# A change to a kernel

A Trainium2 kernel in raw Bass. Each change is traced through the code before it is run; then its result is given, and at the end why.

## The inputs

From the reference program:

~~~python
D_MODEL = 1024
BATCH = 1
SEQ = 512
DEPTH = 4
N_MIXERS = 3
N_NSA = (DEPTH + 2) // 3
N_SGU = (DEPTH + 1) // 3
N_POOL = DEPTH // 3
RMS_EPS = 1e-6
LN_EPS = 1e-5
NEG_INF = -1e30
FORCE_SCORE = 1e9
NSA_HEADS = 16
NSA_KV_GROUPS = 4
NSA_HPG = NSA_HEADS // NSA_KV_GROUPS
NSA_HEAD_DIM = D_MODEL // NSA_HEADS
CMP_BLOCK = 32
CMP_STRIDE = 16
CMP_HIDDEN = 4 * NSA_HEAD_DIM
SEL_BLOCK = 64
SEL_TOPN = 16
WINDOW = 512
NSA_QBLOCK = 64
NSA_IN = NSA_HEADS * NSA_HEAD_DIM + 6 * NSA_KV_GROUPS * NSA_HEAD_DIM + 3 * NSA_HEADS
ROPE_THETA = 500000.0
ROPE_DIM = NSA_HEAD_DIM // 4
SGU_GROUPS = 8
SGU_WIDTH = D_MODEL
SGU_GROUP_DIM = SGU_WIDTH // SGU_GROUPS
SGU_CHUNK = 128
POOL_WINDOWS = (2, 4, 8, 16)
POOL_GROUPS = len(POOL_WINDOWS)
POOL_WIDTH = D_MODEL
POOL_GROUP_DIM = POOL_WIDTH // POOL_GROUPS
FFN_HIDDEN = -(-8 * D_MODEL // (3 * 256)) * 256
kernel_name = 'hybrid_nsa_gmlp_pool_swiglu_trunk'
~~~

The reference program's inputs, by name, type and shape:

~~~text
x: float32 [1, 512, 1024]
positions: int32 [1, 512]
mix_norm: float32 [4, 1024]
ffn_norm: float32 [4, 1024]
final_norm: float32 [1024]
nsa_w_in: float32 [2, 1024, 2608]
nsa_cmp_pos_k: float32 [2, 32, 64]
nsa_cmp_k_w1: float32 [2, 2048, 256]
nsa_cmp_k_w2: float32 [2, 256, 64]
nsa_cmp_pos_v: float32 [2, 32, 64]
nsa_cmp_v_w1: float32 [2, 2048, 256]
nsa_cmp_v_w2: float32 [2, 256, 64]
nsa_w_out: float32 [2, 1024, 1024]
sgu_w_in: float32 [1, 1024, 2048]
sgu_ln_g: float32 [1, 1024]
sgu_ln_b: float32 [1, 1024]
sgu_w_s: float32 [1, 8, 128, 128]
sgu_b_s: float32 [1, 8, 128]
sgu_w_out: float32 [1, 1024, 1024]
pool_w_in: float32 [1, 1024, 1024]
pool_w_grp: float32 [1, 4, 256, 256]
pool_scale: float32 [1, 1024]
pool_w_out: float32 [1, 1024, 1024]
ffn_w_gate_up: float32 [4, 1024, 5632]
ffn_w_down: float32 [4, 2816, 1024]
~~~

## The kernel

This version passes the check below. Parts that the changes do not touch are left out, as marked.

~~~python
from contextlib import ExitStack
import numpy as np
import concourse.bass as bass
from concourse import mybir
F32 = mybir.dt.float32
F32R = mybir.dt.float32r
BF16 = mybir.dt.bfloat16
I32 = mybir.dt.int32
ALU = mybir.AluOpType
ACT = mybir.ActivationFunctionType
AX = mybir.AxisListType
P = 128
S = 512
D = 1024
MT = D // P
TT = S // P
HEADS, GROUPS, DH = 16, 4, 64
NCMP = 32
HIDDEN_TILES = 22
PARTS = (8, 8, 6)
BW = 1024
RING = 4
# ... lines 23 to 29 stand in the diff
MIXERS = (("nsa", 0), ("sgu", 0), ("pool", 0), ("nsa", 1))
MIX_BLOCKS = {"nsa": 38, "sgu": 25, "pool": 18}
FFN_BLOCKS = 2 * HIDDEN_TILES + MT * len(PARTS)
(KC, VC, KS, KWIN, W1K, W1V, W2, Q, GATE, V, NSA_OUT) = (0, 2, 4, 6, 8, 12, 16, 17, 25, 26, 30)
# ... lines 34 to 39 left out
PAR = {}
_at = 0
for _name, _n in (("gn", 9 * MT), ("ln_g", MT), ("ln_b", MT), ("pool_scale", MT), ("pos", 2 * 2 * 16),
                  ("invf", 1), ("anyvalid", 1), ("corr", 4 * POOL_PAD)):
# ... lines 44 to 51 stand in the diff
        self.mix, self.ffn, self.nsa = [], [], []
# ... lines 53 to 66 left out
    def part_block(self, l, p):
        up = self.ffn[l] + sum(2 * n + MT for n in PARTS[:p])
# ... lines 69 to 74 stand in the diff
    with ctx:
        def sb(name, shape, dt):
            return ctx.enter_context(nc.sbuf_tensor(name, shape, dt))
# ... lines 78 to 84 stand in the diff
        w_lo = sb("w_lo", [P, RING, BW], F32R)
        hid_hi = sb("hid_hi", [P, MT, S], F32R)
        hid_lo = sb("hid_lo", [P, MT, S], F32R)
        mix_hi = sb("mix_hi", [P, MT, S], F32R)
        mix_lo = sb("mix_lo", [P, MT, S], F32R)
        big = sb("big", [P, 2 * GROUPS * KCW], F32)
        tmp = sb("tmp", [P, 4, S], F32)
        rstat = sb("rstat", [P, S + 2 * TT], F32)
        vstat = sb("vstat", [P, S + 2 * TT], F32)
        work = sb("work", [P, 2, S], F32)
        work2 = sb("work2", [P, 2, S], F32)
        rope = sb("rope", [P, 2, S], F32)
        sm_hi = sb("sm_hi", [P, GROUPS, 4 * DH], F32R)
        sm_lo = sb("sm_lo", [P, GROUPS, 4 * DH], F32R)
        par = sb("par", [P, PAR_COLS], F32)
        ident = sb("ident", [P, P], F32)
        tril = sb("tril", [P, P], BF16)
        ones = sb("ones", [P, P], F32R)
# ... lines 103 to 109 stand in the diff
        vc_hi = sb("vc_hi", [P, DH], F32R)
# ... lines 111 to 128 stand in the diff
        cm_lo = mix_lo[:, :, :].rearrange("p (v k) t -> p v (k t)", v=2)
        kc2 = big[:, :].rearrange("p (v g t) -> p v g t", v=2, g=GROUPS)
        qf = big[:, 0:MT * S].rearrange("p (m t) -> p m t", m=MT)
# ... lines 132 to 139 left out
        bias_t = work[:, :, :].rearrange("p a b -> p (a b)")
        bs_t = work2[:, :, :].rearrange("p a b -> p (a b)")
# ... lines 142 to 147 stand in the diff
        def tile(t, m):
            return t[:, m, :] if type(m) is int else t[:, bass.ds(m, 1), :].rearrange("p o t -> p (o t)")
        def g_of(n, m):
            return par[:, bass.ds(PAR["gn"] + n * MT + m, 1)]
# ... lines 152 to 158 left out
        block_done = sem("block_done")
        taken = sem("taken")
        xs_hi_ready, xs_lo_ready = sem("xs_hi_ready"), sem("xs_lo_ready")
# ... lines 162 to 167 left out
        con_ready, ones_ready, rope_step, rope_sin = (sem(n) for n in (
            "con_ready", "ones_ready", "rope_step", "rope_sin"))
        tab_ready = sem("tab_ready")
        rq_hi_ready, rq_lo_ready, swapped, rot_b, rotated = (sem(n) for n in (
            "rq_hi_ready", "rq_lo_ready", "swapped", "rot_b", "rotated"))
        kc_rows, key_hi_ready, key_lo_ready = sem("kc_rows"), sem("key_hi_ready"), sem("key_lo_ready")
        kc_pad = sem("kc_pad")
# ... lines 175 to 189 stand in the diff
            sem(n) for n in ("ws_masked", "bias_ready", "u_gelu", "mixed", "sv_ready", "mix_full",
                             "mix_hi_ready", "mix_lo_ready"))
        pool_step, d_full, d_hi, d_lo, y_hi, y_lo, z_pad = (sem(n) for n in (
            "pool_step", "d_full", "d_hi", "d_lo", "y_hi", "y_lo", "z_pad"))
        y_out = sem("y_out")
        norm_of_mixer = lambda l: 2 * l
        norm_of_ffn = lambda l: 2 * l + 1
        def wait_past(eng, sem_, value):
            if not (type(value) is int and value <= 0):
                eng.wait_ge(sem_, value)
# ... lines 200 to 224 left out
        def _(gp):
            def squares(n):
# ... lines 227 to 230 left out
                gp.tensor_tensor(work[:, 0, :], x[:, 0, :], x[:, 0, :], ALU.mult).then_inc(sq_step, 1)
                with gp.Fori(1, MT) as m:
                    wait_x(gp, n, m)
                    gp.wait_ge(sq_step, 2 * m + base - 1)
                    gp.tensor_tensor(work2[:, 0, :], tile(x, m), tile(x, m), ALU.mult).then_inc(sq_step, 1)
# ... lines 236 to 256 stand in the diff
                    group(g)
# ... lines 258 to 266 left out
        def _(act):
            def split(b, slot=None):
# ... lines 269 to 271 left out
                act.wait_ge(raw_full[k], 16 * (nth + 1) if nth is not None else (b - k) * 8 + 16)
                if not (type(b) is int and b < RING):
                    act.wait_ge(block_done, b - RING + 1)
                nc.scalar.activation(w_hi[:, slot, :], raw[:, k, :], ACT.Copy).then_inc(w_hi_ready, 1)
            def split_after(b, slot):
# ... lines 277 to 283 stand in the diff
            def root(n):
                act.wait_ge(var_ready, 2 * (n + 1))
                nc.scalar.activation(rstat[:, :], vstat[:, :], ACT.Sqrt).then_inc(std_ready, 1)
# ... lines 287 to 334 left out
            def nsa(l, a):
# ... lines 336 to 404 left out
                act.wait_ge(block_done, b + 1)
                for t in range(TT):
# ... lines 407 to 469 stand in the diff
                    group(g)
# ... lines 471 to 521 left out
            nc.scalar.activation(tril[:, :], con[:, CON["tril"]:CON["tril"] + P], ACT.Copy).then_inc(con_ready, 1)
            nc.scalar.activation(swap[:, :], con[:, CON["swap"]:CON["swap"] + P], ACT.Copy).then_inc(con_ready, 1)
            nc.scalar.activation(ident_b[:, :], con[:, CON["ident"]:CON["ident"] + P], ACT.Copy
                                 ).then_inc(con_ready, 1)
            nc.scalar.activation(causal_b[:, :], con[:, CON["causal"]:CON["causal"] + P], ACT.Copy
# ... lines 527 to 533 stand in the diff
            for b in range(AHEAD):
                split(b)
            act.wait_ge(rope_step, ROPE_STEPS)
            nc.scalar.activation(rope[:, 1, :], tmp[:, 1, :], ACT.Sin).then_inc(rope_sin, 1)
            nc.scalar.activation(rope[:, 0, :], tmp[:, 2, :], ACT.Sin).then_inc(rope_sin, 1)
# ... lines 539 to 551 left out
        def _(dve):
# ... lines 553 to 558 left out
                split(b + AHEAD, (slot + AHEAD) % RING)
# ... lines 560 to 566 stand in the diff
                nc.vector.tensor_tensor(sq_lo, work[:, 0, :], f32(sq_hi), ALU.subtract).then_inc(sq_lo_ready, 1)
            def rsqrt_steps(v, y, t, sem_, base):
                nc.vector.reciprocal(y, y).then_inc(sem_, 1)
# ... lines 570 to 646 left out
            def nsa(l, a):
# ... lines 648 to 758 left out
                b, slot = B + GATE, (B + GATE) % RING
                split_after(b, slot)
# ... lines 761 to 860 stand in the diff
                for half in range(2):
# ... lines 862 to 993 left out
            angle_step(10, nc.vector.tensor_scalar(turn, ang, float(np.pi / 2), None, ALU.add))
            angle_step(11, nc.vector.tensor_scalar(aux, turn, float(np.pi), -2.0 * float(np.pi), ALU.is_gt,
# ... lines 996 to 1002 stand in the diff
                if kind == "nsa":
# ... lines 1004 to 1017 left out
        def _(pe):
            def mm(out_, w, v, start, stop):
                return nc.tensor.matmul(out_, w, v, start=start, stop=stop)
            def mm3(out_, w, v, start, stop):
                mm(out_, w[0], v[0], start, False)
                mm(out_, w[0], v[1], False, False)
                return mm(out_, w[1], v[0], False, stop)
# ... lines 1025 to 1030 left out
            def project(b, slot, nk, mov, ready=None):
                open_block(b)
                for k in range(nk):
                    if ready is not None:
# ... lines 1035 to 1041 stand in the diff
                pe.wait_ge(sq_lo_ready, n + 1)
                if n == 0:
# ... lines 1044 to 1046 left out
                for t in range(TT):
                    mm(bank[5][:, 2 * t:2 * t + 2], sq_hi[:, bass.ts(t, P)], ones[:, 0:2], True, False)
                    last = mm(bank[5][:, 2 * t:2 * t + 2], sq_lo[:, bass.ts(t, P)], ones[:, 0:2], False, True)
# ... lines 1050 to 1083 left out
            def values(b0, banks, free, width=S):
                pe.wait_ge(taken, free)
                for j in range(4):
                    pe.wait_ge(w_lo_ready, b0 + j + 1)
# ... lines 1088 to 1094 stand in the diff
                B = plan.mix[l]
# ... lines 1096 to 1130 left out
                b, slot = B + GATE, (B + GATE) % RING
# ... lines 1132 to 1138 stand in the diff
                attention(l, a)
# ... lines 1140 to 1162 stand in the diff
                            mm(dst[:, bass.ts(j, NCMP)], q, kc_hi[:, bass.ds(g * NCMP, NCMP)], False, False)
                            last = mm(dst[:, bass.ts(j, NCMP)], q, kc_lo[:, bass.ds(g * NCMP, NCMP)], False, j == 3)
                    else:
                        br, j = (r - 1) // 4, (r - 1) % 4
                        q = q_st[:, j, bass.ts(t, P)]
                        width = P * (t + 1)
# ... lines 1169 to 1171 left out
                        mm(dst[:, 0:width], q, keys[1], False, False)
# ... lines 1173 to 1229 stand in the diff
                for k in range(MT):
# ... lines 1231 to 1255 left out
            def pool(l):
# ... lines 1257 to 1262 left out
                for i in range(2):
# ... lines 1264 to 1268 left out
                    for q in range(4):
# ... lines 1270 to 1274 left out
                        for c in range(2):
                            k = 2 * (2 * i + q // 2) + c
                            pe.wait_ge(d_lo, k + 1)
                            last = mm3(bank[q][:, :], wslot(slot, (2 * q + c) * P), hid(k), c == 0, c == 1)
                    last.then_inc(block_done, 1)
# ... lines 1280 to 1286 stand in the diff
                    nsa(l, a)
# ... lines 1288 to 1332 left out
        both = np.stack([gate, lin], axis=1)
# ... lines 1334 to 1343 left out
    def put(name, v, at=0):
# ... lines 1345 to 1358 left out
    half = ROPE_DIM // 2
# ... lines 1360 to 1367 left out
def _consts():
    con = np.zeros((P, CON_COLS), np.float32)
    r = np.arange(P)
    con[:, CON["ident"]:CON["ident"] + P] = np.eye(P)
    half = ROPE_DIM // 2
# ... lines 1373 to 1378 left out
    n = np.arange(P) % NCMP
# ... lines 1380 to 1386 stand in the diff
    from concourse.bass_utils import run_bass_kernel_spmd
    i = {k: np.asarray(v) for k, v in inputs.items()}
    plan = Plan(mixers)
# ... lines 1390 to 1405 left out
~~~

## The check

Each version is built for the chip and then run in the instruction-level simulator with its race detector on. The run must end, and the outputs must be finite and agree with the reference within bounds. A version can fail by a data race, a semaphore race, a deadlock, NaN or inf, wrong values, a read of memory that it has not written, or a refusal by the build. The simulator fills memory that was never written with NaN and refuses most reads of bytes that still belong to an earlier tile.

## Change 1, to the kernel above

~~~diff
--- before.py
+++ after.py
@@ -23,7 +23,6 @@
 RAW = 2
 AHEAD = RING - 1
 KCW = S + 16
-VW = DH + 2
 POOL_PAD = 16
 RMS_EPS, LN_EPS, NEG = 1e-6, 1e-5, -1e30
 ROPE_THETA, ROPE_DIM = 500000.0, 16
@@ -44,8 +43,8 @@
     PAR[_name] = _at
     _at += _n
 PAR_COLS = _at
-CON = {"ident": 0, "swap": 128, "causal": 256, "tril": 384, "cmask": 512, "blk": 512 + TT * P}
-CON_COLS = CON["blk"] + 4
+CON = {"ident": 0, "swap": 128, "causal": 256, "tril": 384, "cmask": 512, "end": 512 + TT * P}
+CON_COLS = CON["end"]
 class Plan:
     def __init__(self, mixers):
         self.mixers = mixers
@@ -69,6 +68,18 @@
         return up, up + 2 * PARTS[p]
     def norm_blocks(self, n):
         return self.out_block(n // 2) if n % 2 else self.part_block(n // 2 - 1, 2)[1]
+UNITS, PACKS = 9 * TT, 5 * TT
+def pack_end(s):
+    if not 0 <= s < UNITS:
+        return None
+    t, r = s // 9, s % 9
+    return 5 * t + r // 2 if r % 2 == 0 else None
+def pack_splits(c):
+    w = P if c % 5 == 0 else 2 * P * (c // 5 + 1)
+    return [(i, min(S, w - S * i)) for i in range(-(-w // S))]
+def splits_before(c):
+    return sum(len(pack_splits(i)) for i in range(c))
+SPLITS = splits_before(PACKS)
 def build(nc, x_in, positions, stream, params, consts, b_s, out, mixers=MIXERS):
     plan = Plan(mixers)
     ctx = ExitStack()
@@ -78,7 +89,7 @@
         def sem(name):
             return ctx.enter_context(nc.semaphore(name))
         x = sb("x", [P, MT, S], F32)
-        xs_hi = sb("xs_hi", [P, MT * S + 64], F32R)
+        xs_hi = sb("xs_hi", [P, MT, S], F32R)
         xs_lo = sb("xs_lo", [P, MT, S], F32R)
         raw = sb("raw", [P, RAW, BW], F32)
         w_hi = sb("w_hi", [P, RING, BW], F32R)
@@ -103,7 +114,6 @@
         swap = sb("swap", [P, P], F32R)
         ident_b = sb("ident_b", [P, P], BF16)
         causal_b = sb("causal_b", [P, P], BF16)
-        blk = sb("blk", [P, 4], F32R)
         cmask_b = sb("cmask_b", [P, TT, P], BF16)
         kc_hi = sb("kc_hi", [P, P], F32R)
         kc_lo = sb("kc_lo", [P, P], F32R)
@@ -111,18 +121,25 @@
         vc_lo = sb("vc_lo", [P, DH], F32R)
         gates = sb("gates", [P, TT, 3, HEADS], F32)
         nmax = sb("nmax", [P, 4, 4], F32)
-        den = sb("den", [P, 3, 4], F32)
-        wgt = sb("wgt", [P, 3, 4], F32)
+        den = sb("den", [P, 4], F32)
+        cden = sb("cden", [P, 2, 4], F32)
         bnst = sb("bnst", [P, TT, 2, 6], F32)
         mv = sb("mv", [P, TT, 2], F32)
         lstd = sb("lstd", [P, 4, TT], F32)
         bank = [ctx.enter_context(nc.psum_tensor(f"bank{i}", [P, S], F32)) for i in range(8)]
-        xh = xs_hi[:, 0:MT * S].rearrange("p (m t) -> p m t", m=MT)
-        val_hi = xs_hi[:, 0:TT * 8 * VW].rearrange("p (t n c) -> p t n c", t=TT, n=8)
-        val_lo = xs_hi[:, TT * 8 * VW:TT * 8 * (VW + DH)].rearrange("p (t n c) -> p t n c", t=TT, n=8)
-        q_st = xs_lo[:, 0:4, :]
-        pt_hi = xs_lo[:, 4:6, :]
-        pt_lo = xs_lo[:, 6:8, :]
+        q_st = xs_hi[:, 0:4, :]
+        q_by_half = q_st.rearrange("p (jj h) t -> p h jj t", h=2)
+        vs_hi = xs_hi[:, 4:6, :].rearrange("p a (k c) -> p (a k) c", k=2).rearrange(
+            "p t (b h d) -> p t b h d", b=2, h=2)
+        vs_lo = xs_hi[:, 6:8, :].rearrange("p a (k c) -> p (a k) c", k=2).rearrange(
+            "p t (b h d) -> p t b h d", b=2, h=2)
+        pt_hi = xs_lo[:, 0:4, :]
+        pt_lo = xs_lo[:, 4:8, :]
+        val = tmp
+        prob = [w[:, k, :] for w in (work, work2) for k in range(2)]
+        vcr_hi = sm_hi[:, 2:3, :].rearrange("p o (g d) -> p (o g) d", g=GROUPS)
+        vcr_lo = sm_lo[:, 2:3, :].rearrange("p o (g d) -> p (o g) d", g=GROUPS)
+        vcs_hi, vcs_lo = sm_hi[:, 3, 0:P], sm_lo[:, 3, 0:P]
         key_hi = hid_hi[:, :, :].rearrange("p (r g) t -> p r g t", r=2)
         key_lo = hid_lo[:, :, :].rearrange("p (r g) t -> p r g t", r=2)
         cm_hi = mix_hi[:, :, :].rearrange("p (v k) t -> p v (k t)", v=2)
@@ -142,6 +159,7 @@
         v_hi = hid_hi[:, :, :].rearrange("p m t -> p (m t)").rearrange("p (t c) -> p t c", t=TT)
         v_lo = hid_lo[:, :, :].rearrange("p m t -> p (m t)").rearrange("p (t c) -> p t c", t=TT)
         con = big[:, 0:CON_COLS]
+        diag = vstat[:, 0:4 * P].rearrange("p (k n) -> p k n", k=4)
         rrow, rcol = rstat[:, 0:S], rstat[:, S:S + 2 * TT].rearrange("p (t c) -> p t c", c=2)
         def f32(ap):
             return ap.bitcast(F32)
@@ -175,15 +193,16 @@
         cm_full, cm_hi_ready, cm_lo_ready = sem("cm_full"), sem("cm_hi_ready"), sem("cm_lo_ready")
         ch_full, ch_hi_ready = sem("ch_full"), sem("ch_hi_ready")
         kcmp_hi, vcmp_full, vcmp_hi, vcmp_lo = (sem(n) for n in ("kcmp_hi", "vcmp_full", "vcmp_hi", "vcmp_lo"))
-        vcb_zero, vcb_hi, vcb_lo, val_ones, val_hi_ready = (sem(n) for n in (
-            "vcb_zero", "vcb_hi", "vcb_lo", "val_ones", "val_hi_ready"))
+        vcr_ready = sem("vcr_ready")
         gate_ready = sem("gate_ready")
         q_hi_ready, q_lo_ready = sem("q_hi_ready"), sem("q_lo_ready")
-        score_ready, max_ready, prob_ready, prob_t, pt_hi_ready, pt_lo_ready, pv_done = (sem(n) for n in (
-            "score_ready", "max_ready", "prob_ready", "prob_t", "pt_hi_ready", "pt_lo_ready", "pv_done"))
-        cmax_ready = sem("cmax_ready")
-        o_step, den_step, o_sum, o_full, ot_ready, ot_hi_ready, ot_lo_ready = (sem(n) for n in (
-            "o_step", "den_step", "o_sum", "o_full", "ot_ready", "ot_hi_ready", "ot_lo_ready"))
+        score_ready, max_ready, cmax_ready, prob_ready, csum_ready, recip_ready = (sem(n) for n in (
+            "score_ready", "max_ready", "cmax_ready", "prob_ready", "csum_ready", "recip_ready"))
+        cwgt_ready, diag_ready = sem("cwgt_ready"), sem("diag_ready")
+        prob_t, pt_hi_ready, pt_lo_ready, pv_done = (sem(n) for n in (
+            "prob_t", "pt_hi_ready", "pt_lo_ready", "pv_done"))
+        vs_hi_ready, vs_lo_ready, vcs_hi_ready, vcs_lo_ready, o_hi_ready, o_lo_ready = (sem(n) for n in (
+            "vs_hi_ready", "vs_lo_ready", "vcs_hi_ready", "vcs_lo_ready", "o_hi_ready", "o_lo_ready"))
         v_gelu, ln_step, ln_var, ln_std, vn_ready, vn_hi, vn_lo = (sem(n) for n in (
             "v_gelu", "ln_step", "ln_var", "ln_std", "vn_ready", "vn_hi", "vn_lo"))
         ws_masked, bias_ready, u_gelu, mixed, sv_ready, mix_full, mix_hi_ready, mix_lo_ready = (
@@ -236,21 +255,31 @@
                     gp.wait_ge(sq_step, 2 * m + base)
                     gp.tensor_tensor(work[:, 0, :], work[:, 0, :], work2[:, 0, :], ALU.add).then_inc(sq_step, 1)
             def nsa(l, a):
-                gp.wait_ge(block_done, plan.mix[l] + GATE)
-                gp.wait_ge(swapped, 14 * (a + 1))
-                gp.memset(sm_hi[:, :, :].bitcast(F32), 0.0).then_inc(vcb_zero, 1)
-                gp.memset(sm_lo[:, :, :].bitcast(F32), 0.0).then_inc(vcb_zero, 1)
+                gp.wait_ge(vcmp_lo, a + 1)
+                for g in range(GROUPS):
+                    for j in range(4):
+                        for dst, src in ((vcr_hi, vc_hi), (vcr_lo, vc_lo)):
+                            nc.gpsimd.tensor_copy(dst[32 * j:32 * j + 32, g, :], f32(src[32 * g:32 * g + 32, :])
+                                                  ).then_inc(vcr_ready, 1)
                 def group(g):
-                    for t in range(TT):
-                        e = g * TT + (16 * a + t)
-                        gp.wait_ge(o_step, 3 * e + 2)
-                        gp.tensor_tensor(tmp[:, 3, 0:256], work[:, 0, 0:256], work[:, 0, 256:512], ALU.add
-                                         ).then_inc(o_sum, 1)
-                        gp.wait_ge(o_sum, e + 1)
-                        gp.wait_ge(o_step, 3 * e + 3)
-                        wait_past(gp, ot_ready, e)
-                        gp.tensor_tensor(work2[:, 0, 0:256], tmp[:, 3, 0:256], work[:, 1, 0:256], ALU.add
-                                         ).then_inc(o_full, 1)
+                    for s in range(UNITS):
+                        t, r = s // 9, s % 9
+                        u = g * UNITS + (TT * UNITS * a + s)
+                        if r == 0:
+                            e = g * TT + (16 * a + t)
+                            gp.wait_ge(recip_ready, u + 1)
+                            nc.gpsimd.tensor_tensor(cden[:, 1, :], gates[:, t, 0, bass.ds(g * 4, 4)], cden[:, 0, :],
+                                                    ALU.mult).then_inc(cwgt_ready, 1)
+                            gp.wait_ge(cwgt_ready, e + 1)
+                            pc = prob[s % 4][:, 0:P].rearrange("p (j n) -> p j n", j=4)
+                            nc.gpsimd.tensor_tensor(pc, pc, cden[:, 1, :].unsqueeze(2).broadcast_to([P, 4, NCMP]),
+                                                    ALU.mult).then_inc(diag_ready, 1)
+                        else:
+                            gp.wait_ge(recip_ready, u + 1)
+                            head = bass.ds(g * 4 + (r - 1) % 4, 1)
+                            nc.gpsimd.tensor_scalar(diag[:, s % 4, :], ident[:, :],
+                                                    gates[:, t, 1 + (r - 1) // 4, head], den[:, s % 4:s % 4 + 1],
+                                                    ALU.mult, ALU.mult).then_inc(diag_ready, 1)
                 if a == 0:
                     group(0)
                 with gp.Fori(1 if a == 0 else 0, GROUPS) as g:
@@ -277,7 +306,7 @@
                 split(b + AHEAD, (slot + AHEAD) % RING)
             def xs_high(n, m):
                 wait_x(act, n, m)
-                nc.scalar.activation(tile(xh, m), tile(x, m), ACT.Copy, scale=g_of(n, m)).then_inc(xs_hi_ready, 1)
+                nc.scalar.activation(tile(xs_hi, m), tile(x, m), ACT.Copy, scale=g_of(n, m)).then_inc(xs_hi_ready, 1)
             def sum_split(n):
                 act.wait_ge(sq_step, (2 * MT - 1) * (n + 1))
                 nc.scalar.activation(sq_hi, work[:, 0, :], ACT.Copy).then_inc(sq_hi_ready, 1)
@@ -407,63 +436,60 @@
                     nc.scalar.activation(gates[:, t, :, :].rearrange("p a b -> p (a b)"),
                                          bank[slot][:, 48 * t:48 * t + 48], ACT.Sigmoid,
                                          scale=rcol[:, t, 0:1]).then_inc(gate_ready, 1)
-                act.wait_ge(vcb_zero, 2 * (a + 1))
-                act.wait_ge(vcmp_hi, a + 1)
-                for g in range(GROUPS):
-                    for j in range(4):
-                        nc.scalar.activation(sm_hi[32 * j:32 * j + 32, g, DH * j:DH * j + DH],
-                                             f32(vc_hi[32 * g:32 * g + 32, :]), ACT.Copy).then_inc(vcb_hi, 1)
                 for j in range(4):
                     split_after(B + V + j, (B + V + j) % RING)
                 act.wait_ge(block_done, B + V + 4)
-                for t in range(TT):
-                    nc.scalar.activation(val_hi[:, t, :, 0:DH],
-                                         bank[(B + V + t) % RING][:, :].rearrange("p (n c) -> p n c", c=DH),
-                                         ACT.Copy, scale=rcol[:, t, 0:1]).then_inc(val_hi_ready, 1)
-                attention(a)
+                attention(l, a)
                 out_projection(l)
-            def attention(a):
+            def attention(l, a):
+                def stage_high(g, t):
+                    for h in range(2):
+                        nc.scalar.activation(q_by_half[64 * h:64 * h + 64, h, :, bass.ts(t, P)],
+                                             qf[64 * h:64 * h + 64, bass.ds(g * 2, 2), bass.ts(t, P)],
+                                             ACT.Copy, scale=DH ** -0.5).then_inc(q_hi_ready, 1)
+                    act.wait_ge(taken, plan.mix[l] + V + t + 1)
+                    for br in range(2):
+                        v = val[:, t, bass.ds((g + 4 * br) * DH, DH)].unsqueeze(1).broadcast_to([P, 2, DH])
+                        nc.scalar.activation(vs_hi[:, t, br, :, :], v, ACT.Copy).then_inc(vs_hi_ready, 1)
                 def group(g):
-                    u0 = g * 36
-                    for j in range(4):
-                        h = 64 * (j % 2)
-                        wait_past(act, pv_done, u0 + 144 * a)
-                        nc.scalar.activation(q_st[h:h + 64, j:j + 1, :], qf[h:h + 64, bass.ds(g * 2 + j // 2, 1), :],
-                                             ACT.Copy, scale=DH ** -0.5).then_inc(q_hi_ready, 1)
-                    for s in range(36 + 8):
-                        if 0 <= s - 2 < 36:
-                            k = s - 2
-                            u = u0 + (144 * a + k)
-                            width = P if k % 9 == 0 else P * (k // 9 + 1)
-                            act.wait_ge(prob_t, u + 1)
-                            if not (a == 0 and k < 2):
-                                wait_past(act, pv_done, u - 1)
-                            else:
-                                wait_past(act, pv_done, u0)
-                            nc.scalar.activation(pt_hi[:, k % 2, 0:width], bank[2 + k % 2][:, 0:width], ACT.Copy
-                                                 ).then_inc(pt_hi_ready, 1)
-                        if s < 36:
-                            u = u0 + (144 * a + s)
+                    wait_past(act, pv_done, g * PACKS + TT * PACKS * a)
+                    stage_high(g, 0)
+                    act.wait_ge(vcr_ready, 32 * (a + 1))
+                    vc = f32(vcr_hi[:, bass.ds(g, 1), :]).broadcast_to([P, 2, DH])
+                    nc.scalar.activation(vcs_hi.rearrange("p (h d) -> p h d", h=2), vc, ACT.Copy
+                                         ).then_inc(vcs_hi_ready, 1)
+                    for s in range(UNITS + 5):
+                        if s < UNITS:
+                            u = g * UNITS + (TT * UNITS * a + s)
                             width = P if s % 9 == 0 else P * (s // 9 + 1)
                             act.wait_ge(max_ready, u + 1)
-                            if a == 0 and s < 3:
-                                wait_past(act, prob_t, u0)
-                            else:
-                                wait_past(act, prob_t, u - 2)
                             if s % 9 == 0:
-                                nc.scalar.activation(tmp[:, s % 3, 0:P], tmp[:, s % 3, 0:P], ACT.Exp
+                                nc.scalar.activation(prob[s % 4][:, 0:P], prob[s % 4][:, 0:P], ACT.Exp
                                                      ).then_inc(prob_ready, 1)
                             else:
-                                nc.scalar.activation(tmp[:, s % 3, 0:width], bank[s % 2][:, 0:width], ACT.Exp,
-                                                     bias=nmax[:, s % 4, 0:1]).then_inc(prob_ready, 1)
-                        if s % 9 == 7 and s >= 16:
-                            t = (s - 16) // 9
-                            e = g * TT + (16 * a + t)
-                            act.wait_ge(ot_ready, e + 1)
-                            nc.scalar.activation(
-                                mix_hi[:, bass.ds(g * 2, 2), bass.ts(t, P)],
-                                bank[7][:, 0:256].rearrange("p (j q) -> p j q", j=2), ACT.Copy
-                            ).then_inc(ot_hi_ready, 1)
+                                wait_past(act, prob_t, u - 3)
+                                nc.scalar.activation(prob[s % 4][:, 0:width], bank[s % 2][:, 0:width], ACT.Exp,
+                                                     bias=nmax[:, s % 4, 0:1], accum_out=den[:, s % 4:s % 4 + 1]
+                                                     ).then_inc(prob_ready, 1)
+                        c = pack_end(s - 2)
+                        if c is not None:
+                            act.wait_ge(prob_t, g * UNITS + (TT * UNITS * a + s - 1))
+                            wait_past(act, pv_done, g * PACKS + (TT * PACKS * a + c - 1))
+                            for i, w in pack_splits(c):
+                                k = 2 * (c % 2) + i
+                                nc.scalar.activation(pt_hi[:, k, 0:w], bank[2 + k][:, 0:w], ACT.Copy
+                                                     ).then_inc(pt_hi_ready, 1)
+                        if s % 9 == 5 and s < 9 * (TT - 1):
+                            stage_high(g, s // 9 + 1)
+                        if s % 9 == 4 and s >= 13:
+                            t = (s - 13) // 9
+                            act.wait_ge(pv_done, g * PACKS + (TT * PACKS * a + 5 * (t + 1)))
+                            for h in range(2):
+                                nc.scalar.activation(
+                                    mix_hi[64 * h:64 * h + 64, bass.ds(g * 2, 2), bass.ts(t, P)],
+                                    bank[6 + t % 2][64 * h:64 * h + 64, :].rearrange(
+                                        "p (jj h q) -> p h jj q", jj=2, h=2)[:, h, :, :], ACT.Copy
+                                ).then_inc(o_hi_ready, 1)
                 if a == 0:
                     group(0)
                 with act.Fori(1 if a == 0 else 0, GROUPS) as g:
@@ -527,7 +553,6 @@
                                  ).then_inc(con_ready, 1)
             nc.scalar.activation(cmask_b[:, :, :].rearrange("p a b -> p (a b)"),
                                  con[:, CON["cmask"]:CON["cmask"] + TT * P], ACT.Copy).then_inc(con_ready, 1)
-            nc.scalar.activation(blk[:, :], con[:, CON["blk"]:CON["blk"] + 4], ACT.Copy).then_inc(con_ready, 1)
             act.wait_ge(par_full, 16)
             for m in range(MT):
                 xs_high(0, m)
@@ -560,7 +585,7 @@
             def xs_low(n, m, at):
                 dve.wait_ge(xs_hi_ready, at + 1)
                 nc.vector.scalar_tensor_tensor(out=tile(xs_lo, m), in0=tile(x, m), scalar=g_of(n, m),
-                                               in1=f32(tile(xh, m)), op0=ALU.mult, op1=ALU.subtract
+                                               in1=f32(tile(xs_hi, m)), op0=ALU.mult, op1=ALU.subtract
                                                ).then_inc(xs_lo_ready, 1)
             def sum_split(n):
                 dve.wait_ge(sq_hi_ready, n + 1)
@@ -761,100 +786,87 @@
                 dve.wait_ge(gate_ready, 4 * (a + 1))
                 nc.vector.tensor_scalar(gates[:, 0, 0, :], gates[:, 0, 0, :], col("anyvalid", 0), None, ALU.mult
                                         ).then_inc(taken, 1)
-                dve.wait_ge(vcb_zero, 2 * (a + 1))
-                dve.wait_ge(vcmp_lo, a + 1)
-                for g in range(GROUPS):
-                    for j in range(4):
-                        nc.vector.tensor_copy(sm_lo[32 * j:32 * j + 32, g, DH * j:DH * j + DH],
-                                              f32(vc_lo[32 * g:32 * g + 32, :])).then_inc(vcb_lo, 1)
                 for j in range(4):
                     split_after(B + V + j, (B + V + j) % RING)
                 dve.wait_ge(block_done, B + V + 4)
-                nc.vector.memset(f32(val_hi[:, :, :, DH:DH + 1]), 1.0).then_inc(val_ones, 1)
-                nc.vector.memset(f32(val_hi[:, :, :, DH + 1:DH + 2]), 0.0).then_inc(val_ones, 1)
                 for t in range(TT):
-                    dve.wait_ge(val_hi_ready, 4 * a + t + 1)
-                    psum = bank[(B + V + t) % RING][:, :].rearrange("p (n c) -> p n c", c=DH)
-                    nc.vector.scalar_tensor_tensor(out=val_lo[:, t, :, :], in0=psum, scalar=rcol[:, t, 0:1],
-                                                   in1=f32(val_hi[:, t, :, 0:DH]), op0=ALU.mult,
-                                                   op1=ALU.subtract).then_inc(taken, 1)
-                attention(a)
+                    nc.vector.tensor_scalar(val[:, t, :], bank[(B + V + t) % RING][:, :], rcol[:, t, 0:1], None,
+                                            ALU.mult).then_inc(taken, 1)
+                attention(l, a)
                 out_projection(l)
-            def attention(a):
+            def attention(l, a):
+                def stage_low(g, t):
+                    for h in range(2):
+                        dve.wait_ge(q_hi_ready, g * 2 * TT + (8 * TT * a + 2 * t + h + 1))
+                        nc.vector.scalar_tensor_tensor(
+                            out=q_by_half[64 - 64 * h:128 - 64 * h, h, :, bass.ts(t, P)],
+                            in0=qf[64 * h:64 * h + 64, bass.ds(g * 2, 2), bass.ts(t, P)], scalar=DH ** -0.5,
+                            in1=f32(q_by_half[64 * h:64 * h + 64, h, :, bass.ts(t, P)]), op0=ALU.mult,
+                            op1=ALU.subtract).then_inc(q_lo_ready, 1)
+                    for br in range(2):
+                        dve.wait_ge(vs_hi_ready, g * 2 * TT + (8 * TT * a + 2 * t + br + 1))
+                        v = val[:, t, bass.ds((g + 4 * br) * DH, DH)].unsqueeze(1).broadcast_to([P, 2, DH])
+                        nc.vector.tensor_tensor(vs_lo[:, t, br, :, :], v, f32(vs_hi[:, t, br, :, :]), ALU.subtract
+                                                ).then_inc(vs_lo_ready, 1)
                 def group(g):
-                    u0 = g * 36
-                    for j in range(4):
-                        h = 64 * (j % 2)
-                        dve.wait_ge(q_hi_ready, g * 4 + (16 * a + j + 1))
-                        nc.vector.scalar_tensor_tensor(
-                            out=q_st[64 - h:128 - h, j:j + 1, :], in0=qf[h:h + 64, bass.ds(g * 2 + j // 2, 1), :],
-                            scalar=DH ** -0.5, in1=f32(q_st[h:h + 64, j:j + 1, :]), op0=ALU.mult, op1=ALU.subtract
-                        ).then_inc(q_lo_ready, 1)
-                    for s in range(36 + 8):
-                        if s < 36:
-                            u = u0 + (144 * a + s)
+                    stage_low(g, 0)
+                    dve.wait_ge(vcs_hi_ready, g + (4 * a + 1))
+                    vc = f32(vcr_lo[:, bass.ds(g, 1), :]).broadcast_to([P, 2, DH])
+                    nc.vector.tensor_copy(vcs_lo.rearrange("p (h d) -> p h d", h=2), vc).then_inc(vcs_lo_ready, 1)
+                    for s in range(UNITS + 5):
+                        if s < UNITS:
+                            u = g * UNITS + (TT * UNITS * a + s)
                             width = P if s % 9 == 0 else P * (s // 9 + 1)
                             dve.wait_ge(score_ready, u + 1)
                             if s % 9 == 0:
                                 sc = bank[s % 2][:, 0:P].rearrange("p (j n) -> p j n", j=4)
-                                e = g * TT + (16 * a + s // 9)
                                 nc.vector.tensor_reduce(nmax[:, s % 4, :], sc, AX.X, ALU.max, negate=True
                                                         ).then_inc(cmax_ready, 1)
-                                dve.wait_ge(cmax_ready, e + 1)
-                                if a == 0 and s < 3:
-                                    wait_past(dve, prob_t, u0)
-                                else:
-                                    wait_past(dve, prob_t, u - 2)
+                                dve.wait_ge(cmax_ready, g * TT + (16 * a + s // 9 + 1))
+                                wait_past(dve, prob_t, u - 3)
                                 nc.vector.tensor_tensor(
-                                    tmp[:, s % 3, 0:P].rearrange("p (j n) -> p j n", j=4), sc,
+                                    prob[s % 4][:, 0:P].rearrange("p (j n) -> p j n", j=4), sc,
                                     nmax[:, s % 4, :].unsqueeze(2).broadcast_to([P, 4, NCMP]), ALU.add
                                 ).then_inc(max_ready, 1)
                             else:
                                 nc.vector.tensor_reduce(nmax[:, s % 4, 0:1], bank[s % 2][:, 0:width], AX.X,
                                                         ALU.max, negate=True).then_inc(max_ready, 1)
-                        if 0 <= s - 2 < 36:
-                            k = s - 2
-                            u = u0 + (144 * a + k)
-                            width = P if k % 9 == 0 else P * (k // 9 + 1)
-                            dve.wait_ge(pt_hi_ready, u + 1)
-                            nc.vector.tensor_tensor(pt_lo[:, k % 2, 0:width], bank[2 + k % 2][:, 0:width],
-                                                    f32(pt_hi[:, k % 2, 0:width]), ALU.subtract
-                                                    ).then_inc(pt_lo_ready, 1)
-                        if s >= 12 and (s - 12) % 9 == 0:
-                            evacuate(a, g, (s - 12) // 9)
-                        if s % 9 == 7 and s >= 16:
-                            t = (s - 16) // 9
-                            e = g * TT + (16 * a + t)
-                            dve.wait_ge(ot_hi_ready, e + 1)
-                            nc.vector.tensor_tensor(
-                                mix_lo[:, bass.ds(g * 2, 2), bass.ts(t, P)],
-                                bank[7][:, 0:256].rearrange("p (j q) -> p j q", j=2),
-                                f32(mix_hi[:, bass.ds(g * 2, 2), bass.ts(t, P)]), ALU.subtract
-                            ).then_inc(ot_lo_ready, 1)
+                        if 1 <= s <= UNITS:
+                            dve.wait_ge(prob_ready, g * UNITS + (TT * UNITS * a + s))
+                            if s % 9 == 1:
+                                e = g * TT + (16 * a + s // 9)
+                                wait_past(dve, cwgt_ready, e)
+                                nc.vector.tensor_reduce(
+                                    cden[:, 0, :], prob[(s - 1) % 4][:, 0:P].rearrange("p (j n) -> p j n", j=4),
+                                    AX.X, ALU.add).then_inc(csum_ready, 1)
+                                dve.wait_ge(csum_ready, e + 1)
+                                nc.vector.reciprocal(cden[:, 0, :], cden[:, 0, :]).then_inc(recip_ready, 1)
+                            else:
+                                d = den[:, (s - 1) % 4:(s - 1) % 4 + 1]
+                                nc.vector.reciprocal(d, d).then_inc(recip_ready, 1)
+                        c = pack_end(s - 2)
+                        if c is not None:
+                            for i, w in pack_splits(c):
+                                k = 2 * (c % 2) + i
+                                dve.wait_ge(pt_hi_ready, g * SPLITS + (TT * SPLITS * a + splits_before(c) + i + 1))
+                                nc.vector.tensor_tensor(pt_lo[:, k, 0:w], bank[2 + k][:, 0:w], f32(pt_hi[:, k, 0:w]),
+                                                        ALU.subtract).then_inc(pt_lo_ready, 1)
+                        if s % 9 == 5 and s < 9 * (TT - 1):
+                            stage_low(g, s // 9 + 1)
+                        if s % 9 == 4 and s >= 13:
+                            t = (s - 13) // 9
+                            for h in range(2):
+                                dve.wait_ge(o_hi_ready, g * 2 * TT + (8 * TT * a + 2 * t + h + 1))
+                                half = slice(64 * h, 64 * h + 64)
+                                nc.vector.tensor_tensor(
+                                    mix_lo[half, bass.ds(g * 2, 2), bass.ts(t, P)],
+                                    bank[6 + t % 2][half, :].rearrange("p (jj h q) -> p h jj q", jj=2, h=2)[:, h, :, :],
+                                    f32(mix_hi[half, bass.ds(g * 2, 2), bass.ts(t, P)]), ALU.subtract
+                                ).then_inc(o_lo_ready, 1)
                 if a == 0:
                     group(0)
                 with dve.Fori(1 if a == 0 else 0, GROUPS) as g:
                     group(g)
-            def evacuate(a, g, t):
-                e = g * TT + (16 * a + t)
-                dve.wait_ge(pv_done, g * 36 + (144 * a + 9 * (t + 1)))
-                heads = [bank[4 + r][:, 0:4 * VW].rearrange("p (j c) -> p j c", c=VW) for r in range(2)]
-                nc.vector.reciprocal(den[:, 0, :], bank[6][:, 256:260]).then_inc(den_step, 1)
-                nc.vector.reciprocal(den[:, 1, :], heads[0][:, :, DH]).then_inc(den_step, 1)
-                nc.vector.reciprocal(den[:, 2, :], heads[1][:, :, DH]).then_inc(den_step, 1)
-                dve.wait_ge(den_step, e * 4 + 3)
-                nc.vector.tensor_tensor(wgt[:, :, :], den[:, :, :], gates[:, t, :, bass.ds(g * 4, 4)], ALU.mult
-                                        ).then_inc(den_step, 1)
-                dve.wait_ge(den_step, e * 4 + 4)
-                wait_past(dve, o_full, e)
-                wide = [wgt[:, r, :].unsqueeze(2).broadcast_to([P, 4, DH]) for r in range(3)]
-                terms = [work[:, 1, 0:256], work[:, 0, 0:256], work[:, 0, 256:512]]
-                for r in (1, 2):
-                    nc.vector.tensor_tensor(terms[r].rearrange("p (j c) -> p j c", c=DH), heads[r - 1][:, :, 0:DH],
-                                            wide[r], ALU.mult).then_inc(o_step, 1)
-                nc.vector.tensor_tensor(terms[0].rearrange("p (j c) -> p j c", c=DH),
-                                        bank[6][:, 0:256].rearrange("p (j c) -> p j c", c=DH), wide[0], ALU.mult
-                                        ).then_inc(o_step, 1)
             def sgu(l):
                 B = plan.mix[l]
                 sum_split(norm_of_mixer(l))
@@ -996,7 +1008,7 @@
                                                    ALU.mult))
             angle_step(12, nc.vector.tensor_tensor(turn, turn, aux, ALU.add))
             angle_step(13, nc.vector.tensor_scalar(turn, turn, PI_F, -PI_F, ALU.min, ALU.max))
-            dve.wait_ge(con_ready, 7)
+            dve.wait_ge(con_ready, 6)
             dve.wait_ge(rope_sin, 2)
             a = 0
             for l, (kind, _) in enumerate(plan.mixers):
@@ -1035,7 +1047,7 @@
                         pe.wait_ge(ready[0], ready[1] + k + 1)
                     last = mm3(bank[slot][:, :], wslot(slot, k * P), mov(k), k == 0, k == nk - 1)
                 last.then_inc(block_done, 1)
-            xs = lambda k: (xh[:, k, :], xs_lo[:, k, :])
+            xs = lambda k: (xs_hi[:, k, :], xs_lo[:, k, :])
             hid = lambda k: (hid_hi[:, k, :], hid_lo[:, k, :])
             mix = lambda k: (mix_hi[:, k, :], mix_lo[:, k, :])
             def norm(n):
@@ -1088,7 +1100,7 @@
                     for kk in range(2):
                         k = 2 * j + kk
                         for t in range(TT):
-                            x_t = (xh[:, k, bass.ts(t, P)], xs_lo[:, k, bass.ts(t, P)])
+                            x_t = (xs_hi[:, k, bass.ts(t, P)], xs_lo[:, k, bass.ts(t, P)])
                             last = mm3(bank[banks[t]][:, :], x_t, wslot((b0 + j) % RING, kk * S, S), k == 0, k == 7)
                     last.then_inc(block_done, 1)
             def nsa(l, a):
@@ -1132,7 +1144,7 @@
                 open_block(b)
                 for t in range(TT):
                     for k in range(MT):
-                        last = mm3(bank[slot][:, 48 * t:48 * t + 48], (xh[:, k, bass.ts(t, P)], xs_lo[:, k, bass.ts(t, P)]),
+                        last = mm3(bank[slot][:, 48 * t:48 * t + 48], (xs_hi[:, k, bass.ts(t, P)], xs_lo[:, k, bass.ts(t, P)]),
                                    wslot(slot, k * 48, 48), k == 0, k == MT - 1)
                 last.then_inc(block_done, 1)
                 values(B + V, [(B + V + t) % RING for t in range(TT)], B + V)
@@ -1140,23 +1152,15 @@
                 out_projection(l)
             def attention(l, a):
                 pe.wait_ge(taken, plan.mix[l] + NSA_OUT)
-                pe.wait_ge(val_ones, 2 * (a + 1))
                 pe.wait_ge(key_hi_ready, 16 * (a + 1))
                 pe.wait_ge(key_lo_ready, 16 * (a + 1))
-                pe.wait_ge(vcb_hi, 16 * (a + 1))
-                pe.wait_ge(vcb_lo, 16 * (a + 1))
-                pe.wait_ge(con_ready, 7)
                 def scores(g, s):
                     t, r = s // 9, s % 9
                     dst = bank[s % 2]
-                    u = g * 36 + (144 * a + s)
-                    if a == 0 and s < 2:
-                        wait_past(pe, prob_ready, g * 36)
-                    else:
-                        wait_past(pe, prob_ready, u - 1)
-                    if s == 0:
-                        pe.wait_ge(q_lo_ready, g * 4 + (16 * a + 4))
+                    u = g * UNITS + (TT * UNITS * a + s)
+                    wait_past(pe, prob_ready, u - 1)
                     if r == 0:
+                        pe.wait_ge(q_lo_ready, g * 2 * TT + (8 * TT * a + 2 * (t + 1)))
                         mm(dst[:, 0:P], ident_b[:, :], cmask_b[:, t, :], True, False)
                         for j in range(4):
                             q = q_st[:, j, bass.ts(t, P)]
@@ -1173,57 +1177,54 @@
                         last = mm(dst[:, bass.ts(t, P)], ident_b[:, :], causal_b[:, :], False, True)
                     last.then_inc(score_ready, 1)
                 def turn(g, s):
-                    u = g * 36 + (144 * a + s)
-                    pe.wait_ge(prob_ready, u + 1)
-                    if a == 0 and s < 2:
-                        wait_past(pe, pt_lo_ready, g * 36)
+                    t, r = s // 9, s % 9
+                    c = 5 * t + (r + 1) // 2
+                    pe.wait_ge(diag_ready, g * UNITS + (TT * UNITS * a + s + 1))
+                    if r == 0 or r % 2:
+                        before = splits_before(c - 1) if c else splits_before(PACKS - 1) - SPLITS
+                        wait_past(pe, pt_lo_ready, g * SPLITS + (TT * SPLITS * a + before))
+                    if r == 0:
+                        last = nc.tensor.transpose(bank[2 + 2 * (c % 2)][:, 0:P], prob[s % 4][:, 0:P], ident[:, :])
                     else:
-                        wait_past(pe, pt_lo_ready, u - 1)
-                    for kb in range(1 if s % 9 == 0 else s // 9 + 1):
-                        last = nc.tensor.transpose(bank[2 + s % 2][:, bass.ts(kb, P)],
-                                                   tmp[:, s % 3, bass.ts(kb, P)], ident[:, :])
+                        for kb in range(t + 1):
+                            at = 2 * P * (kb % 2) + P * ((r - 1) % 2)
+                            last = mm(bank[2 + 2 * (c % 2) + kb // 2][:, at:at + P], prob[s % 4][:, bass.ts(kb, P)],
+                                      diag[:, s % 4, :], True, True)
                     last.then_inc(prob_t, 1)
-                def products(g, s):
-                    t, r = s // 9, s % 9
-                    pe.wait_ge(pt_lo_ready, g * 36 + (144 * a + s + 1))
-                    if r == 0:
-                        wait_past(pe, o_step, g * 12 + (48 * a + 3 * t))
-                        p = (pt_hi[:, s % 2, 0:P], pt_lo[:, s % 2, 0:P])
-                        v = [m[:, bass.ds(g, 1), :].rearrange("p o c -> p (o c)") for m in (sm_hi, sm_lo)]
-                        mm3(bank[6][:, 0:256], p, v, True, True)
-                        mm(bank[6][:, 256:260], p[0], blk[:, :], True, False)
-                        last = mm(bank[6][:, 256:260], p[1], blk[:, :], False, True)
+                def products(g, c):
+                    t, p = c // 5, c % 5
+                    k = 2 * (c % 2)
+                    pe.wait_ge(pt_lo_ready, g * SPLITS + (TT * SPLITS * a + splits_before(c + 1)))
+                    if p == 0:
+                        wait_past(pe, o_lo_ready, g * 2 * TT + (8 * TT * a + 2 * (t - 1)))
+                        if t == 0:
+                            pe.wait_ge(vcs_lo_ready, g + (4 * a + 1))
+                        for j in range(4):
+                            row = slice(NCMP * j, NCMP * j + NCMP)
+                            last = mm3(bank[6 + t % 2][:, bass.ts(j, P)], (vcs_hi[row, :], vcs_lo[row, :]),
+                                       (pt_hi[row, k, 0:P], pt_lo[row, k, 0:P]), True, False)
                     else:
-                        br, j = (r - 1) // 4, (r - 1) % 4
-                        o = bank[4 + br][:, j * VW:(j + 1) * VW]
+                        br, pair = (p - 1) // 2, (p - 1) % 2
+                        if p == 1:
+                            pe.wait_ge(vs_lo_ready, g * 2 * TT + (8 * TT * a + 2 * (t + 1)))
                         for kb in range(t + 1):
-                            vh, vl = [v[:, kb, bass.ds(g + 4 * br, 1), :].rearrange("p o c -> p (o c)")
-                                      for v in (val_hi, val_lo)]
-                            mm(o, pt_hi[:, s % 2, bass.ts(kb, P)], vh, kb == 0, False)
-                            mm(o[:, 0:DH], pt_hi[:, s % 2, bass.ts(kb, P)], vl, False, False)
-                            last = mm(o, pt_lo[:, s % 2, bass.ts(kb, P)], vh, False, kb == t)
+                            v = [m[:, kb, br, :, :].rearrange("p h d -> p (h d)") for m in (vs_hi, vs_lo)]
+                            pt = [m[:, k + kb // 2, bass.ts(kb % 2, 2 * P)] for m in (pt_hi, pt_lo)]
+                            last = mm3(bank[6 + t % 2][:, bass.ts(pair, 2 * P)], v, pt, False, br == 1 and kb == t)
                     last.then_inc(pv_done, 1)
                 def group(g):
-                    for s in range(36 + 8):
-                        if s < 36:
+                    for s in range(UNITS + 4):
+                        if s < UNITS:
                             scores(g, s)
-                        if 0 <= s - 2 < 36:
+                        if 0 <= s - 2 < UNITS:
                             turn(g, s - 2)
-                        if 0 <= s - 3 < 36:
-                            products(g, s - 3)
-                        if s >= 15 and (s - 15) % 9 == 0:
-                            e = g * TT + (16 * a + (s - 15) // 9)
-                            pe.wait_ge(o_full, e + 1)
-                            wait_past(pe, ot_lo_ready, e)
-                            for j in range(2):
-                                last = nc.tensor.transpose(bank[7][:, bass.ts(j, P)], work2[:, 0, bass.ts(j, P)],
-                                                           ident[:, :])
-                            last.then_inc(ot_ready, 1)
+                        if pack_end(s - 4) is not None:
+                            products(g, pack_end(s - 4))
                 if a == 0:
                     group(0)
                 with pe.Fori(1 if a == 0 else 0, GROUPS) as g:
                     group(g)
-                pe.wait_ge(ot_lo_ready, 16 * (a + 1))
+                pe.wait_ge(o_lo_ready, 8 * TT * (a + 1))
             def sgu(l):
                 B = plan.mix[l]
                 n = norm_of_mixer(l)
@@ -1280,7 +1281,7 @@
                 pe.wait_ge(taken, B + POOL_OUT)
                 pe.wait_ge(y_lo, 6)
                 out_projection(l)
-            pe.wait_ge(con_ready, 7)
+            pe.wait_ge(con_ready, 6)
             a = 0
             for l, (kind, _) in enumerate(plan.mixers):
                 if kind == "nsa":
@@ -1380,7 +1381,6 @@
     for t in range(TT):
         ok = (16 * n[None, :] + 31 <= P * t + r[:, None]) & (n[None, :] < 31)
         con[:, CON["cmask"] + P * t:CON["cmask"] + P * (t + 1)] = np.where(ok, 0.0, NEG)
-    con[:, CON["blk"]:CON["blk"] + 4] = (r[:, None] // NCMP == np.arange(4)[None, :])
     return con
 def kernel(mixers=MIXERS, **inputs):
     import concourse.bacc as bacc
~~~

### Trace

1. The diff, hunk by hunk.
- Constants: `VW` and the `blk` columns go; `UNITS`=36, `PACKS`=20 and split counters arrive.
- Buffers: `xs_hi` becomes [P, MT, S]; `den` and `cden` are reshaped; views `q_st`, `vs_hi/lo`, `pt_hi/lo`, `val`, `prob`, `vcr`, `vcs` and `diag` lie over `xs_hi`, `xs_lo`, `tmp`, `work`/`work2`, `sm` and `vstat`.
- Semaphores: the `vcb`, `val_ones`, `den_step` and `ot` families go; `vcr_ready`, `recip_ready`, `cwgt_ready`, `diag_ready`, `vs_*`, `vcs_*`, `o_hi/lo_ready` arrive.
- GpSimd: replicates `vc`, scales compressed probabilities, builds gate diagonals.
- ACT: stages q and v, runs Exp with `accum_out`, splits packs, evacuates banks 6 and 7.
- DVE: maxima, sums, reciprocals, low parts. `con_ready` 7 becomes 6.
- PE: `turn` multiplies by `diag`; `products` forms transposed outputs, summing all three branches in bank 6 or 7.

2. Pack arithmetic. Even r gives pack ends: r=0→5t, 2→5t+1, 8→5t+4. In `turn`, `c = 5 * t + (r + 1) // 2` gives r=1,2→5t+1, the same pack. Widths are 128 for c%5==0, else 256(t+1): splits per t are 5, 5, 9, 9, so SPLITS=28. Banks `2 + k` with k=2(c%2)+i are 2 to 5. Scores use 0,1 and outputs 6,7, so the eight banks do not overlap.

3. Can `turn` overwrite a bank still being split? For c=2 it waits for `splits_before(1)`=1, which is pack 0. For c=0 of the next group it waits for all but pack 19's splits, that is through pack 18, the even bank pair. For c=1 it waits for the whole previous group. `wait_past(pe, pt_lo_ready, ...)` closes this.

4. `prob`, `den` and `diag` have four slots. Unit u=4 reuses slot 0. ACT executes `wait_past(act, prob_t, u - 3)`, so `turn` of unit 0 is complete; for r=0 the DVE makes the same wait before its write and ACT follows through `max_ready`. GpSimd reaches `diag` only after `recip_ready` u+1, which follows that Exp. The `den` slot is read by GpSimd before `diag_ready`, which `turn` waits for. No reuse is early.

5. Deadlock? At PE trip s, `turn(s-2)` needs the DVE's reciprocal in its trip s-1, which needs `scores(s-1)`, issued one PE trip earlier, and pack_end(s-4)'s low split, which needs `turn(s-4)` from PE trip s-2. The `pv_done` count c-1 needs the pack two back, which ends at least three units earlier and is issued by PE trip s-3. First evacuation: trip 13 on ACT needs pack 4, ended at unit 8, issued at PE trip 12. Last: ACT trip 40 needs pack 19, issued at PE trip 39; `range(UNITS + 5)` includes 40. PE output bank at t=2 waits for two `o_lo_ready`, those of t=0. The order is acyclic.

6. Staging. `q_hi_ready` and `q_lo_ready` rise by 2 per t, 8 per group, 32 per layer: `8 * TT * a` agrees. `vs_hi_ready` rises likewise. `vcr_ready` rises 4·4·2=32 per layer, as awaited. `vcs_lo` is read by PE after `vcs_lo_ready`. Staging overwrites `xs_hi` only after `act.wait_ge(block_done, B + V + 4)`, when PE's value products have finished reading it. Other users of rows 2 and 3 of `sm` stand in left-out lines.

7. Operand legality. The GpSimd operands (`cden`, `gates`, `ident`, `den`, `prob`) all lie in SBUF. `vcs_hi[row, :]` starts at partitions 0, 32, 64 and 96, which the Trainium skill's TensorE page names as legal tile positions. The removed `blk` activation accounts for the drop from 7 to 6.

8. Now the accumulation in `products`. For p==0:
`for j in range(4): ... mm3(bank[6 + t % 2][:, bass.ts(j, P)], (vcs_hi[row, :], vcs_lo[row, :]), ..., True, False)`.
`mm3` passes `start` to its first matmul, so each j issues one with start=True. The stationary operand is 32×128, so the output covers 128 partitions: all four quadrants. Does a later j disturb an earlier j that is not finished? The group is left open: `stop` is False and later packs add with `mm3(bank[6 + t % 2][:, bass.ts(pair, 2 * P)], v, pt, False, ...)`.

9. The Trainium skill's PSUM page states that a first matmul clears the written bits, not the data, over the whole 2 KiB bank for every quadrant it writes, whichever columns it addresses. The bank is 512 fp32 columns, all of `bank[6]`. With t=0:
- j=0 clears the bank and sets bits on columns 0–127.
- j=1 clears the bank again, including columns 0–127, then sets 128–255.
- j=2 likewise leaves only 256–383 set.
- j=3 leaves only 384–511 set.

10. Pack c=1 (p=1, br=0, pair=0, kb=0) writes columns 0–255 with start False. Their bits are clear, so the first matmul overwrites: the compressed contributions of heads 0 and 1 vanish. The next two matmuls add. Pack c=2 writes columns 256–511: head 2's columns are overwritten, head 3's are added. Packs 3 and 4 find bits set and add. So three of four heads in each group lose the compressed branch, gate times attention over `vc`, for every t, g and both nsa layers. At t=0 many early queries have no valid block and `anyvalid` multiplies `gates[:, 0, 0, :]`, but t=1 to 3 carry real weight.

11. Does other code show the safe form? In `scores`, one start over `dst[:, 0:P]` with `cmask_b` precedes four column groups with start False; no second start falls inside. The removed `products` ran its value groups one after another with no group reopened. The new four starts differ from both.

12. A second question on these lines: the four j use row tiles at 0, 32, 64, 96 writing the same bank and quadrants. The Trainium skill's PSUM page warns that different row tiles must not access one bank at once, and only queue order separates them. On the chip this is a possible collision; whether the race detector pairs two instructions of one engine is not shown.

13. Evacuation indices: `"p (jj h q) -> p h jj q"` selects head 2jj+h on partition half h, matching the pair and column layout and the duplicated values. By the bits alone, the numbers reaching `mix_hi` are finite, because lost bits lead to overwriting and every column is written.

14. Ranking: the repeated start in step 9 is certain on every schedule. The row-tile conflict is only possible. The semaphores and slots traced hold. The forecast is a run that ends with wrong values, since heads 0 to 2 of each group miss their compressed branch.

Verdict before the run: it gives wrong values (chance of passing: 13 in 100).

### Result

The version failed with a data race.

~~~text
PsumBankConflict: PSUM bank conflict (core 0): PE WRITE(bank6) and the earlier PE WRITE(bank6) both use PSUM bank 6, partitions 0-31, and nothing orders them: the earlier instruction is PE instruction #845 and engine PE is only synchronized with PE instructions through #837. PSUM collision: two Tensor Engine matmuls from different row tiles (stationary operands at SBUF partitions 0 and 32, tiling mode 32x128) write the same PSUM bank quadrant (partitions 0-127 and 0-127) without ordering. The PE array runs different row tiles of one tiling mode concurrently; on trn2 this is NRT error 1004 (PSUM_COLLISION) at 4 or more fp32 columns per matmul and silently wrong sums at 1-2 columns.
Prior Instruction I-11228 :  PE Matmult out=[dt.float32@bank6_set:[[512, 128], [1, 128]]] in=[dt.float32r@xs_lo_set:[[4096, 32], [1, 128]], dt.float32r@sm_lo_set+768:[[1024, 32], [1, 128]]] start_tensor_calc=False stop_tensor_calc=False tile_size=(32, 128) tile_position=(0, 0) 
Current Instruction I-11229 :  PE Matmult out=[dt.float32@bank6_set+128:[[512, 128], [1, 128]]] in=[dt.float32r@xs_lo_set+131072:[[4096, 32], [1, 128]], dt.float32r@sm_hi_set+33536:[[1024, 32], [1, 128]]] start_tensor_calc=True stop_tensor_calc=False tile_size=(32, 128) tile_position=(32, 0) 
~~~

## Trying a fix

Step 12: the message's row tiles (0, 0) and (32, 0) are j=0's last matmul and j=1's first on bank6, with no wait between. All three handovers in `products` need one. The start_tensor_calc=True on I-11229 is step 9's separate fault, also mended.

~~~diff
--- before.py
+++ after.py
@@ -194,5 +194,5 @@
         ch_full, ch_hi_ready = sem("ch_full"), sem("ch_hi_ready")
         kcmp_hi, vcmp_full, vcmp_hi, vcmp_lo = (sem(n) for n in ("kcmp_hi", "vcmp_full", "vcmp_hi", "vcmp_lo"))
-        vcr_ready = sem("vcr_ready")
+        vcr_ready, row_done = sem("vcr_ready"), sem("row_done")
         gate_ready = sem("gate_ready")
         q_hi_ready, q_lo_ready = sem("q_hi_ready"), sem("q_lo_ready")
@@ -1201,7 +1201,11 @@
                             pe.wait_ge(vcs_lo_ready, g + (4 * a + 1))
                         for j in range(4):
+                            if j > 0:
+                                pe.wait_ge(row_done, g * 3 * TT + (12 * TT * a + 3 * t + j))
                             row = slice(NCMP * j, NCMP * j + NCMP)
                             last = mm3(bank[6 + t % 2][:, bass.ts(j, P)], (vcs_hi[row, :], vcs_lo[row, :]),
-                                       (pt_hi[row, k, 0:P], pt_lo[row, k, 0:P]), True, False)
+                                       (pt_hi[row, k, 0:P], pt_lo[row, k, 0:P]), j == 0, False)
+                            if j < 3:
+                                last.then_inc(row_done, 1)
                     else:
                         br, pair = (p - 1) // 2, (p - 1) % 2
~~~

Each later row tile waits for the previous tile's last matmul, and one start clears the bank once, so all four column groups survive until packs 1 to 4 add. `row_done` rises 3 per t, 12 per group, 48 per layer, matching the waits. The fourth tile keeps `pv_done`. The remaining risk is another fault that the early stop hid, such as a left-out user of the `sm` rows. Chance of passing: 77 in 100.

The patched version stopped with an error in the simulator.

~~~text
RuntimeError: I-11316: start=False matmul into bank6 outside an open accumulation group in that PSUM bank (none started, already stopped, or the data belongs to another group): missing start=True?
~~~

### A second try, on top of the first

The race is gone: the run passed the row tiles, and an accumulation fault behind them now shows. The message says that I-11316 adds into bank6 outside an open group. For one t, `products` opens the bank once, at j == 0, and all later matmuls have start False. Its last argument `br == 1 and kb == t` holds in pack 3 (pair 0) and again in pack 4 (pair 1), because both have br 1. So pack 3 closes the bank's group, and pack 4, which starts with start False, finds it stopped; likely I-11316 is pack 4's first matmul at t=0. That line came with the change. The repair must stop the group once, after its last matmul, so the condition has to name p == 4. `scores` already does so with j == 3.

~~~diff
--- before.py
+++ after.py
@@ -1215,5 +1215,5 @@
                             v = [m[:, kb, br, :, :].rearrange("p h d -> p (h d)") for m in (vs_hi, vs_lo)]
                             pt = [m[:, k + kb // 2, bass.ts(kb % 2, 2 * P)] for m in (pt_hi, pt_lo)]
-                            last = mm3(bank[6 + t % 2][:, bass.ts(pair, 2 * P)], v, pt, False, br == 1 and kb == t)
+                            last = mm3(bank[6 + t % 2][:, bass.ts(pair, 2 * P)], v, pt, False, p == 4 and kb == t)
                     last.then_inc(pv_done, 1)
                 def group(g):
~~~

One start at j == 0 and one stop at pack 4's last kb now bracket every matmul that bank 6 or 7 receives for a t. The stop covers columns 256 to 511 only, while the evacuation reads all 512; `scores` likewise stops on its last column group and is read whole, so this should hold. No count changes. The remaining risk lies in later code not yet reached, such as the second nsa layer and left-out users of shared buffers. Chance of passing: 80 in 100.

The patched version passed the check.

The pass confirms both repairs together: the waits order the four row tiles, one start opens the bank and one stop closes it; neither edit of the first try was tested alone. The patched version was not run on a chip. The patch cures the race and the bit loss. It gives up overlap between the four row tiles. The moved stop satisfies the simulator's bookkeeping only, since a chip ignores that flag.

## Why change 1 failed

The deciding rule, on the PSUM page named in step 12, is that TensorE writes from different row tiles of one tiling mode to one bank quadrant must be ordered by software; disjoint columns do not help. The page reports error 1004 at 4 or more columns, and these writes have 128. Before the change, `products` multiplied all 128 rows of `pt_hi[:, s % 2, 0:P]` by the compressed values laid block-diagonally in `sm_hi` and `sm_lo`, so the heads shared one row tile.

The second fault is against the simulator's rule on accumulation groups: here a matmul with start False needs an open group in its bank. The removed code met it by giving each value group its own start and its own stop, at `kb == 0` and `kb == t`. On a chip the early stop would change no result: by the same page, the flag for a group's last matmul has no observable effect.

The trace in hindsight. Step 12 had the right lines but left them open: "whether the race detector pairs two instructions of one engine is not shown". Step 14 then ranked the conflict "only possible". The PSUM rule cited in step 12 already excludes queue order as protection across row tiles, and the printed loop has no wait between j=0 and j=1. The clash comes before any output is compared. Step 7 is right that the tile positions are legal, but that does not settle which bank the tiles share.

The bit loss in steps 8 to 10 follows from the PSUM page and stands as a fault of its own, not run to a comparison.

Step 8 shortened the later packs' `mm3` call before its last argument, and so passed over the stop that pack 3 sets while pack 4 is still to come.

Step 5 says the pack two back is issued "by PE trip s-3". It ends no later than unit s-5, and products run four trips later, so the bound is PE trip s-1; no cycle results. Step 1 calls `cden` reshaped, but the diff adds it as a new buffer and removes `wgt`.

To carry over. When a change slices matmul operands to fewer than 128 partitions, list each matmul's row tile and output bank quadrants; two different row tiles of one tiling mode on one bank quadrant need a wait or an explicit drain between them, even on one queue and with disjoint columns. Then check that accumulation groups open together in one bank quadrant share a single start, on the first matmul issued there; in this kernel the simulator also needs the stop to come only on the last.
